# A change to a kernel

A Trainium2 kernel in raw Bass. Each change is traced through the code before it is run; then its result is given, and at the end why.

## The inputs

From the reference program:

~~~python
D_MODEL = 2048
BATCH = 1
SEQ = 256
DEPTH = 1
CHUNK = 64
N_MIXERS = 4
CONV_KERNEL = 31
LN_EPS = 1e-5
RWKV_HEAD_DIM = 64
RWKV_HEADS = D_MODEL // RWKV_HEAD_DIM
DECAY_LORA = 96
AAA_LORA = 96
GATE_LORA = 256
GN_EPS = 64e-5
SHORT_KERNEL = 3
FOX_HEAD_DIM = 128
FOX_HEADS = D_MODEL // FOX_HEAD_DIM
Q_BLOCK = 128
D_FF = 4 * D_MODEL
RMS_EPS = 1e-6
D_MIX = D_MODEL
D_POOL = D_MIX // 2
POOL_WINDOWS = (2, 4, 8, 16)
N_POOL_GROUPS = len(POOL_WINDOWS)
POOL_GROUP = D_POOL // N_POOL_GROUPS
D_ATTN = D_MIX - D_POOL
N_HEADS = 8
HEAD_DIM = D_ATTN // N_HEADS
IDX_HEADS = 16
IDX_DIM = 64
INDEXER_SCALE = (IDX_HEADS * IDX_DIM) ** -0.5
MAX_TOPK = 256
N_BUCKETS = 32
MAX_DISTANCE = 128
PEER_HEADS = 8
PEER_KEYS = 128
N_EXPERTS = PEER_KEYS * PEER_KEYS
PEER_QDIM = 256
PEER_HALF = PEER_QDIM // 2
PEER_TOPK = 16
PEER_CHUNK = 128
ALPHA = (2 * DEPTH) ** 0.25
BETA = (8 * DEPTH) ** -0.25
NEG_INF = -1e30
D_IN = sum(SPLIT_SIZES)
_drawn_inputs = setup_inputs
def setup_inputs(seed=0):
    out = dict(first_inputs(seed))
    for name, value in second_inputs(seed + 1).items():
        if name != "x":
            out[name + "_2"] = value
    return out
def setup_inputs(seed=0):
    import zlib
    import numpy as np
    out = dict(_drawn_inputs(seed))
    spreads = {}
    factors = {'norm1_g': 3.041,
     'cc_b_in': 3.117,
     'cc_ln_g': 2.944,
     'cc_ln_b': 3.298,
     'ln2_b_2': 2.79,
     'norm2_g': 3.358,
     'cc_dw_b': 3.354,
     'cc_b_out': 3.996}
    for name, (base, spread) in spreads.items():
        noise = np.random.default_rng([zlib.crc32(name.encode()), seed]).standard_normal(out[name].shape)
        drawn = base * np.exp(spread * noise) if base else spread * noise
        out[name] = __import__('jax').numpy.asarray(drawn.astype(out[name].dtype))
    for name, factor in factors.items():
        out[name] = (out[name] * factor).astype(out[name].dtype)
    return out
~~~

## The kernel

This version passes the check below. Parts that the changes do not touch are left out, as marked.

~~~python
from contextlib import ExitStack
import concourse.bass as bass
from concourse import mybir
F32 = mybir.dt.float32
F32R = mybir.dt.float32r
U32 = mybir.dt.uint32
ACT = mybir.ActivationFunctionType
ALU = mybir.AluOpType
AX = mybir.AxisListType.X
P = 128
TOK = 256
NT = TOK // P
D = 2048
KT = D // P
# ... lines 15 to 54 left out
TO_MEAN = -KT / SHIFT_TILES
CHUNKS = ((0, 2), (2, 4), (4, 8), (8, 12), (12, 16))
# ... lines 57 to 62 left out
def build(nc, a, out):
    with ExitStack() as ctx:
# ... lines 65 to 74 left out
        X = at("X", o_x, [P, KT, TOK])
        T = at("T", o_t, [P, KT, TOK])
        fold = T[:, KT - 4:KT]
        A = at("A", o_ah, [P, 2, KT, TOK], F32R)
        assert o_al == o_ah + KT * TOK * 4
        A_hi, A_lo = A[:, 0], A[:, 1]
# ... lines 81 to 85 left out
        VT = at("VT", o, [P, V_END]); o += V_END * 4
        dwT = at("dwT", o, [P, KT, 32]); o += KT * 32 * 4
# ... lines 88 to 103 left out
        Z = at("Z", o_z, [P, KT, TOK])
        B = at("B", o_z + 16 * KB, [P, 2, KT, TOK], F32R)
# ... lines 106 to 111 left out
        tile_sum = at("tile_sum", o_z + 56 * KB, [P, TOK])
        rstd2 = at("rstd2", o_z + 57 * KB, [P, TOK])
        xsq = at("xsq", o_z + 58 * KB, [P, 4, TOK])
        proj = at("proj", o_z, [P, 40, TOK])
        wt = at("wt", o_z + 48 * KB, [P, KT, 144])
# ... lines 117 to 131 left out
        qh = at("qh", o_z, [P, KT, TOK])
        hnat = at("hnat", o_z + 16 * KB, [P, NT, D])
        s_sc = (at("s_sc0", o_z + 32 * KB, [P, KT, KEYS]), at("s_sc1", o_z + 40 * KB, [P, KT, KEYS]))
# ... lines 135 to 178 left out
        rows_raw = at("rows_raw", o_raw, [P, RING // 2, D])
        def row(t, j):
            if j < RING // 2:
                return rows_split[:, j, :]
            return (rows_raw if t else rows_act)[:, j - RING // 2, :]
        part_row = {**{f"s{j}": rows_split[:, j, :] for j in range(4)}, **{f"r{j}": rows_raw[:, j, :] for j in range(4)},
                    "x1": at("row_x1", o_z + 40 * KB, [P, D])[:], "x2": at("row_x2", o_z + 56 * KB, [P, D])[:],
                    "x3": at("row_x3", o_z + 16 * KB, [P, D])[:], "x4": at("row_x4", o_z + 24 * KB, [P, D])[:]}
        def last_use(name):
            return TOK // 2 + HALF + max(n for n, used in enumerate(PART_ROWS) if used == name)
        wmat = at("wmat", base, [P, NT * PARTS, KEYS, PART])
        hot = at("hot", o_z, [P, 2, 2, 4, KEYS])
        v_bytes = DENSE * 4
        v_hi = (at("v_hi0", o_z + 34 * KB + V_SLOTS * v_bytes, [P, DENSE], F32R), at("v_hi1", o_z, [P, DENSE], F32R))
        g_lo = at("g_lo", o_z + v_bytes, [P, 2, NT, P], F32R)
        assert v_bytes + 2 * KB <= 8 * KB
        rest = at("rest", o_z + 8 * KB, [P, NT, REST])
        g_hi = at("g_hi", o_z + 8 * KB + NT * REST * 4, [P, 2, NT, P], F32R)
        assert 8 * KB + NT * REST * 4 + 2 * KB <= 16 * KB - 1536
        vrows = at("vrows", o_z + 16 * KB, [P, RING, REST])
        assert RING * REST * 4 <= 18 * KB
        v_raw = at("v_raw", o_z + 34 * KB, [P, V_SLOTS, DENSE])
        v_lo = at("v_lo", o_z + 34 * KB, [P, V_SLOTS, DENSE], F32R)
        assert 34 * KB + (V_SLOTS + 1) * v_bytes <= 64 * KB
        gb = (at("gain", base, [P, D]), at("shift2", base + 16 * KB, [P, D]))
        y = at("y", base + 48 * KB, [P, NT, D])
        def psum(name):
# ... lines 206 to 211 stand in the diff
            return [sem(n) for n in names]
        raw_in = sems(*[f"raw_in{c}" for c in range(4)])
        hi_done, lo_done = sems("hi_done", "lo_done")
        sub_used = sem("sub_used")
        bank_done = sems(*[f"bank_done{m}" for m in range(4)])
        bank_free = sems(*[f"bank_free{m}" for m in range(4)])
        passed = sem("passed")
        consts_in, cst2_in, rows_in = sems("consts_in", "cst2_in", "rows_in")
        part_in = sems(*[f"part_in{c}" for c in range(4)])
        xsq_ok, xsc_ok = sems("xsq_ok", "xsc_ok")
        xadd_ok, ssq_ok, sum_ok, proj_ok = sems("xadd_ok", "ssq_ok", "sum_ok", "proj_ok")
        vt_ps, vt_ok, x_ps, x_ok = sems("vt_ps", "vt_ok", "x_ps", "x_ok")
        rbB_ok, brow_ps, brow_ok, brow_out = sems("rbB_ok", "brow_ps", "brow_ok", "brow_out")
        conv_step, dve_step, diag_ok, taps_ps = sems("conv_step", "dve_step", "diag_ok", "taps_ps")
        rsq_ok, hidh_ok, hid_ok = sems("rsq_ok", "hidh_ok", "hid_ok")
        NORMS = ("rms1", "lnc", "rms2", "rms3", "ln1")
        n_mean, n_meansb, n_cent, n_sq, n_var, n_eps, n_root, n_out, n_hi, n_op = (
            {n: sem(f"{n}_{what}") for n in NORMS if n[0] == "l" or what in ("out", "hi", "op")
             or n != "rms1" and what in ("mean", "sq", "eps", "root")}
            for what in ("mean", "meansb", "cent", "sq", "var", "eps", "root", "out", "hi", "op"))
        silu_ok, warm_xeps_ok = sems("silu_ok", "warm_xeps_ok")
        fold_ok, relu_ok = sems("fold_ok", "relu_ok")
        wt_in, wt2_ok, poolw_in, BT_in, tail_ps, tail_ok = sems("wt_in", "wt2_ok", "poolw_in", "BT_in", "tail_ps", "tail_ok")
        pooled_ok, pool_ps, pm_ok, pm_hi, mix_op = sems("pooled_ok", "pool_ps", "pm_ok", "pm_hi", "mix_op")
        idx_ps, idx_rel, idx_acc = sems("idx_ps", "idx_rel", "idx_acc")
        v_ps, v_ok, lg_ps, lg_ok, cen_ok, exp_ok, prob_ok = sems(
# ... lines 238 to 248 left out
        half_ok, half_ps = n_hi["ln1"], n_op["ln1"]
# ... lines 250 to 275 left out
        def _(sp):
# ... lines 277 to 314 left out
            for g in range(1, 4):
                G = G_QRY + g
# ... lines 317 to 344 left out
        def _(pool):
            def low_weights(first, end):
                with pool.Fori(first, end) as G:
                    for s in range(SUBS):
                        pool.wait_ge(hi_done, G * SUBS + (s + 1))
                        nc.gpsimd.tensor_tensor(w_lo[:, s % 4], raw[:, s // 2, 2 * (s % 2):2 * (s % 2) + 2, :],
                                                w_hi[:, s % 4].bitcast(F32), ALU.subtract).then_inc(lo_done, 1)
            def centred_and_summed():
# ... lines 353 to 359 left out
                for n, (first, end, other) in enumerate(((0, 4, 4), (0, 4, 8), (0, 2, 2), (0, 1, 1))):
                    pool.wait_ge(n_sq["lnc"], min(n + 2, 3))
                    pool.wait_ge(n_cent["lnc"], 4 + n)
                    nc.gpsimd.tensor_tensor(T[:, first:end, :], T[:, first:end, :], T[:, other:other + end - first, :], ALU.add
# ... lines 364 to 429 left out
        def _(pe):
            def group(hi, lo, G, ready, base, step, order, hooks, both=None):
                for s in range(SUBS):
# ... lines 433 to 436 left out
                    for m in range(4):
                        if s == 0:
                            pe.wait_ge(bank_free[m], G + 1)
                        for k in range(2):
# ... lines 441 to 443 left out
                            if both is not None:
                                nc.tensor.matmul(bank[m][:].rearrange("p (s t) -> p s t", s=2), wh, both[:, :, kt, :],
                                                 start=(kt == 0), stop=False)
                                last = nc.tensor.matmul(bank[m][:, TOK:2 * TOK], wl, hi[:, kt, :], start=False,
                                                        stop=(kt == KT - 1))
# ... lines 449 to 451 left out
                            last = nc.tensor.matmul(dst, wl, hi[:, kt, :], start=False, stop=(kt == KT - 1))
# ... lines 453 to 461 left out
            def mean_of_sum(ready, value, done):
                pe.wait_ge(ready, value)
                nc.tensor.matmul(misc[0][:, 0:TOK], ones, tile_sum[:], start=True, stop=True).then_inc(done, 1)
# ... lines 465 to 471 left out
            def turn_taps():
                pe.wait_ge(rows_in, 32)
                pe.wait_ge(n_out["rms1"], KT)
# ... lines 475 to 484 left out
            for r in range(KT // 2):
# ... lines 486 to 490 left out
            for r in range(KT // 2):
# ... lines 492 to 500 left out
            groups(A_hi, A_lo, G_IN, 1, n_op["rms1"], order=swap, hooks={6: turn_taps})
            pe.wait_ge(vt_ok, 2)
            pe.wait_ge(n_out["rms1"], KT)
# ... lines 504 to 525 left out
            with pe.Fori(1, 7) as g:
                group(A_hi, A_lo, g, n_op["rms1"], 0, 1, swap, {1: lambda: taps(g - 1)})
            group(A_hi, A_lo, 7, n_op["rms1"], 0, 1, swap, {1: lambda: taps(6), 2: first_tiles})
# ... lines 529 to 538 left out
            for k in (12, 13):
                add_to(bank[1], T, k, start=k == 12)
            pe.wait_ge(n_cent["lnc"], 8)
            add_to(bank[1], T, 0)
# ... lines 543 to 547 left out
            for k in (14, 15):
                last = add_to(bank[1], T, k, stop=k == 15)
            last.then_inc(n_var["lnc"], 1)
            groups(B_hi, B_lo, G_OUT, 4, n_op["lnc"], both=B)
            groups(A_hi, A_lo, G_MLP, 4, n_op["rms2"], step=2, both=A)
            mean_of_sum(ssq_ok, KT, n_mean["rms2"])
            groups(B_hi, B_lo, G_MLP + 4, 4, hid_ok, step=2, both=B)
            with pe.Fori(1, 4) as q:
                groups(A_hi, A_lo, q * 8 + G_MLP, 4, n_op["rms2"], step=2, both=A)
                groups(B_hi, B_lo, q * 8 + (G_MLP + 4), 4, hid_ok, base=q * KT, step=2, both=B)
            def project(i, hooks={}):
                groups(A_hi, A_lo, G_PROJ + i, 1, n_op["rms3"], step=2, hooks=hooks)
# ... lines 560 to 570 left out
            project(0, {7: lambda: mean_of_sum(ssq_ok, 2 * KT, n_mean["rms3"])})
            project(1)
            def tail_columns():
                pe.wait_ge(wt2_ok, 1)
                pe.wait_ge(n_out["rms3"], 2 * KT)
                for k in range(KT):
                    nc.tensor.matmul(misc[0][:, 0:TOK], wt[:, k, 0:P], X[:, k, :], start=(k == 0), stop=(k == KT - 1))
                for t in range(NT):
                    for k in range(KT):
                        last = nc.tensor.matmul(misc[1][:, t * 16:t * 16 + 16], X[:, k, t * P:(t + 1) * P],
                                                wt[:, k, P:P + 16], start=(k == 0), stop=(k == KT - 1))
# ... lines 582 to 661 left out
            groups(A_hi, A_lo, G_MIX, 3, mix_op, both=A)
            groups(A_hi, A_lo, G_MIX + 3, 1, mix_op, hooks={2: first_sum}, both=A)
            def rest_sum(m):
                pe.wait_ge(bank_free[m], G_QRY + 1)
                return nc.tensor.matmul(misc[2][:, 0:TOK], ones, X[:, SHIFT_TILES + m, :], start=(m == 0), stop=(m == 3))
            def rest_squares(m):
                pe.wait_ge(n_sq["ln1"], 3 + m + 1)
                return nc.tensor.matmul(misc[1][:, 0:TOK], ones, T[:, SHIFT_TILES + m, :], start=False, stop=(m == 3))
            pe.wait_ge(sum_ok, SHIFT_TILES + 1)
            for k in range(2):
                nc.tensor.matmul(misc[1][:, 0:TOK], ones, T[:, k, :], start=(k == 0), stop=False)
# ... lines 673 to 684 left out
            def tokens_turned(first):
                for r in range(first, first + 4):
                    if r >= 4:
                        pe.wait_ge(hn_ok, r - 3)
                    for i in range(4):
                        t, k = r // 4, 4 * (r % 4) + i
                        last = nc.tensor.transpose(misc[r % 4][:, i * P:(i + 1) * P], X[:, k, t * P:(t + 1) * P], ident)
# ... lines 692 to 715 left out
            def first_queries(*tiles):
                for m in tiles:
                    pe.wait_ge(bank_free[m], G_QRY + 1)
                for k in range(KT):
                    pe.wait_ge(n_out["ln1"], 2 * (k // 2) + 2)
                    pe.wait_ge(raw_in[k // 4], (G_QRY + 9) * 16)
                    for m in tiles:
                        last = nc.tensor.matmul(bank[m][:, 0:TOK], raw[:, k // 4, k % 4, m * P:(m + 1) * P], X[:, k, :],
                                                start=(k == 0), stop=(k == KT - 1))
                        if m == 3 and k % 2 and k < KT - 1:
                            last.then_inc(sub_used, 1)
                        if k == KT - 1:
                            last.then_inc(bank_done[m], 1)
            def queries(G, hooks):
                for s in range(SUBS):
# ... lines 731 to 734 left out
                    for m in range(4):
                        if s == 0:
                            pe.wait_ge(bank_free[m], G + 1)
                        for k in range(2):
                            kt = 2 * s + k
                            last = nc.tensor.matmul(bank[m][:, 0:TOK],
                                                    raw[:, s // 2, 2 * (s % 2) + k, m * P:(m + 1) * P],
                                                    X[:, kt, :], start=(kt == 0), stop=(kt == KT - 1))
# ... lines 743 to 859 left out
        def _(act):
            def round_sub(G, s, raw_count):
                act.wait_ge(raw_in[s // 2], raw_count)
                if s >= 4:
                    act.wait_ge(sub_used, G * 7 + (s - 3))
                elif s == 3:
                    if not (isinstance(G, int) and G == 0):
                        act.wait_ge(bank_done[3], G)
                elif not (isinstance(G, int) and G == 0):
                    act.wait_ge(sub_used, G * 7 + (s - 2))
                nc.scalar.copy(w_hi[:, s % 4], raw[:, s // 2, 2 * (s % 2):2 * (s % 2) + 2, :]).then_inc(hi_done, 1)
            def ahead(G, now, then, last=False, middle=None, first=3):
                for s in range(first, SUBS):
                    round_sub(G, s, now)
                if middle:
                    middle()
                if not last:
                    for s in range(3):
                        round_sub(G + 1, s, then)
            def landed(G):
                return (G + 9) * 16
            def squares(n, src, first, end):
                nc.scalar.activation(T[:, first:end, :], src[:, first:end, :], ACT.Square).then_inc(n_sq[n], 1)
            def first_mean(n, ps, out):
                act.wait_ge(n_mean[n], 1)
                nc.scalar.mul(out, ps, TO_MEAN).then_inc(n_meansb[n], 1)
            def rest_of_mean(n, ps, pair):
                act.wait_ge(n_mean[n], 2)
                nc.scalar.mul(pair[:, 0, :], ps, -1.0).then_inc(n_meansb[n], 1)
                nc.scalar.activation(pair[:, 1, :], ps, ACT.Square).then_inc(n_meansb[n], 1)
            def take_root(n):
                act.wait_ge(n_eps[n], 1)
                nc.scalar.activation(root[:], rstd[:], ACT.Sqrt).then_inc(n_root[n], 1)
            def rms_tiles(n, g, base):
# ... lines 894 to 900 stand in the diff
            VEC = (("norm1_g", V_N1), ("norm2_g", V_N2), ("final_g", V_FIN), ("cc_b_in", V_BV), ("cc_dw_b", V_DWB),
                   ("cc_ln_g", V_LNG), ("cc_ln_b", V_LNB), ("cc_b_out", V_BOUT), ("ln1_g", V_L1G),
                   ("ln1_b", V_L1B), ("pool_scale", V_PSC))
            for name, col in VEC:
                v = a[name].rearrange("(r c) -> r c", c=P) if name == "final_g" else a[name][0].rearrange("(r c) -> r c", c=P)
                act.dma_start(vrow[col % P:col % P + v.shape[0], col // P, :], v).then_inc(
                    consts_in, 16)
            act.dma_start(rb[:], a["rel_bias"]).then_inc(rows_in, 16)
            act.dma_start(dwn[0:4 * TAPS, :], a["cc_dw"][0].rearrange("j (c n) -> (j c) n", c=4)).then_inc(rows_in, 16)
            def load_table(function, n):
                nc.scalar.activation(warm[:, n:n + 1], warm[:, 7:8], function)
            act.wait_ge(warm_xeps_ok, 1)
            load_table(ACT.Sqrt, 0)
            for c in range(4):
                act.wait_ge(part_in[c], 16)
                nc.scalar.activation(T[:, 2 * c:2 * c + 2, :], xnat[:, 0, 512 * c:512 * c + 512].rearrange("p (k n) -> p k n", k=2),
                                     ACT.Square, accum_out=xstat[:, 0, c:c + 1]).then_inc(xsq_ok, 1)
            act.wait_ge(warm_xeps_ok, 2)
            nc.scalar.activation(xstat[:, :, 6], xstat[:, :, 5], ACT.Sqrt).then_inc(xsq_ok, 1)
            for r in range(8):
                if r == 3:
                    act.wait_ge(vt_ps, 1)
                    nc.scalar.copy(VT[:], bank[0][:, 0:V_END]).then_inc(vt_ok, 1)
                act.wait_ge(x_ps, r + 1)
                nc.scalar.copy(X[:, 2 * r:2 * r + 2, :], x_banks[r][:].rearrange("p (k t) -> p k t", k=2)).then_inc(x_ok, 1)
            for s in range(2):
                round_sub(0, s, 32)
            for r in range(8):
                if r == 2:
                    round_sub(0, 2, 32)
                act.wait_ge(n_out["rms1"], 2 * r + 2)
                nc.scalar.copy(A_hi[:, 2 * r:2 * r + 2, :], T[:, 2 * r:2 * r + 2, :]).then_inc(n_hi["rms1"], 1)
# ... lines 933 to 938 left out
            def sigmoids(g):
                for i in range(2):
# ... lines 941 to 943 left out
                    nc.scalar.activation(sig[:, i, :], bank[i][:, 0:TOK], ACT.Sigmoid,
                                         bias=VT[:, bass.ds(V_BG + i + 2 * g, 1)]).then_inc(bank_free[i], 1)
            def gates(g):
                sigmoids(g)
                if not (isinstance(g, int) and g == 0):
                    act.wait_ge(taps_ps, 2 * g)
                    act.sem_inc(passed, 1)
                tap_diagonals(g, range(PE_TAPS))
            def taps_in():
                act.wait_ge(vt_ps, 2)
                nc.scalar.copy(dwT[:, :, 0:TAPS].rearrange("p (c b) j -> p b c j", c=4),
                               misc[3][:, 0:16 * TAPS].rearrange("p (b j c) -> p b c j", b=4, c=4)).then_inc(vt_ok, 1)
            ahead(0, 32, 64, middle=taps_in)
            act.wait_ge(vt_ok, 2)
            gates(0)
            for h in range(HEADS):
                act.wait_ge(brow_ps, h + 1)
                nc.scalar.copy(brow[:, h, :], misc[h % 4][:, 0:384]).then_inc(brow_ok, 1)
            act.wait_ge(brow_ok, HEADS)
            act.dma_start(scratch.rearrange("(h p x) -> p h x", p=P, x=384), brow[:]).then_inc(brow_out, 16)
            with act.Fori(1, 7) as g:
                ahead(g, (g + 1) * 32, (g + 2) * 32)
                gates(g)
            for s in range(3, SUBS):
                round_sub(7, s, 8 * 32)
                if s == 3:
                    act.wait_ge(taps_ps, 14)
                tap_diagonals(7, range(LAST_TAPS)[(s - 3) * LAST_TAPS // 5:(s - 2) * LAST_TAPS // 5])
                if s == 5:
                    first_mean("lnc", misc[2][:, TOK:2 * TOK], mean_sb[:])
# ... lines 974 to 979 stand in the diff
                squares("lnc", Z, 4 * p, 4 * p + 4)
            act.wait_ge(n_cent["lnc"], 4)
            squares("lnc", Z, 12, 14)
            act.wait_ge(conv_step, 7 * CONV_STEPS + LAST_STEPS)
            squares("lnc", Z, 14, 16)
            rest_of_mean("lnc", bank[0][:, 0:TOK], sig)
# ... lines 986 to 991 stand in the diff
                                         scale=VT[:, V_LNG + k:V_LNG + k + 1]).then_inc(silu_ok, 1)
                act.wait_ge(silu_ok, end)
                nc.scalar.copy(B_hi[:, first:end, :], T[:, first:end, :]).then_inc(n_hi["lnc"], 1)
            MORE = 7
            def four_more(G):
                for s in range(3, MORE):
# ... lines 998 to 1004 stand in the diff
                for m in range(4):
                    act.wait_ge(bank_done[m], G + 1)
                    act.sem_inc(passed, 1)
                    nc.scalar.copy(fold[:, m, :], bank[m][:, TOK:2 * TOK]).then_inc(fold_ok, 1)
            def mlp_in(q):
                for g in range(4):
                    G = q * 8 + (G_MLP + g)
                    ahead(G, landed(G), landed(G + 1), first=MORE if isinstance(q, int) and q == 0 and g == 0 else 3)
                    fold_banks(G)
                    for m in range(4):
                        act.wait_ge(bank_free[m], G + 2)
                        nc.scalar.activation(relu[:, m, :], sq[:, m, :], ACT.Relu).then_inc(relu_ok, 1)
                    for m in range(4):
                        act.wait_ge(relu_ok, q * 16 + (4 * g + m + 1))
                        nc.scalar.activation(B_hi[:, 4 * g + m, :], relu[:, m, :], ACT.Square).then_inc(hidh_ok, 1)
                    act.wait_ge(hidh_ok, q * 16 + (4 * g + 4))
            def mlp_out(q):
                with act.Fori(0, 4) as g:
                    G = q * 8 + g + (G_MLP + 4)
                    ahead(G, landed(G), landed(G + 1))
                    fold_banks(G)
            mlp_in(0)
            take_root("rms2")
            mlp_out(0)
            with act.Fori(1, 3) as q:
                mlp_in(q)
                mlp_out(q)
            mlp_in(3)
            for g in range(4):
                G = G_MLP + 28 + g
                ahead(G, landed(G), landed(G + 1), first=MORE if g else 3)
                fold_banks(G)
                four_more(G + 1)
                rms_tiles("rms3", g, KT)
            def small_weights():
                take_root("rms3")
                act.wait_ge(n_op["rms3"], KT)
# ... lines 1042 to 1052 left out
            def keys_twice():
                act.wait_ge(wt_in, 64)
                nc.scalar.copy(wt[:, :, 0:64], wt[:, :, 64:128]).then_inc(wt2_ok, 1)
            def tail():
                act.wait_ge(tail_ps, 1)
                act.wait_ge(n_op["rms3"], KT)
                nc.scalar.copy(kidx[:], misc[0][:, 0:TOK]).then_inc(tail_ok, 1)
# ... lines 1060 to 1067 left out
            def pool_scaled():
                for g in range(4):
                    act.wait_ge(pool_ps, g + 1)
                    for o in range(2):
                        nc.scalar.mul(proj[:, 2 * g + o, :], misc[g][:, o * TOK:(o + 1) * TOK],
                                      VT[:, V_PSC + 2 * g + o:V_PSC + 2 * g + o + 1]).then_inc(pm_ok, 1)
# ... lines 1074 to 1076 left out
            def values(i):
                for kb in range(NT):
                    act.wait_ge(v_ps, 2 * i + kb + 1)
                    nc.scalar.copy(vnat[:, kb, 512 * i:512 * i + 512], misc[2 + kb][:]).then_inc(v_ok, 1)
            def turned(b, before):
                for r in range(2 * (b + 1)):
                    act.wait_ge(pT_ps, before + r + 1)
                    nc.scalar.copy(pT[b][:, 4 * r:4 * r + 4, :], misc[r][:].rearrange("p (i q) -> p i q", i=4)
# ... lines 1085 to 1091 left out
            for i in range(10):
                G = G_PROJ + i
                ahead(G, landed(G), landed(G + 1), middle=middles.get(i), first=3 if i else MORE)
# ... lines 1095 to 1098 left out
            for p in range(2):
                act.wait_ge(pm_ok, 4 * p + 4)
                nc.scalar.copy(A_hi[:, 4 * p:4 * p + 4, :], proj[:, 4 * p:4 * p + 4, :]).then_inc(pm_hi, 1)
            values(1)
            for n, (b, i) in enumerate(((1, 0), (0, 0), (1, 1), (0, 1))):
                act.wait_ge(att_ps, n + 1)
                nc.scalar.copy(A_hi[:, 8 + 4 * i:12 + 4 * i, b * P:(b + 1) * P],
                               misc[n][:].rearrange("p (i q) -> p i q", i=4)).then_inc(att_hi, 1)
            load_table(ACT.Sqrt, 3)
            with act.Fori(G_MIX, G_QRY - 1) as G:
                ahead(G, landed(G), landed(G + 1))
            act.dma_start(subk[:], a["peer_subkeys"][0].rearrange("i k d -> k i d")).then_inc(subk_in, 16)
            for s in range(3, SUBS):
                round_sub(G_QRY - 1, s, landed(G_QRY - 1))
                if s == 4:
                    first_mean("ln1", misc[0][:, 0:TOK], misc[0][:, TOK:2 * TOK])
                if s > 4:
                    act.wait_ge(n_cent["ln1"], s - 4)
                    squares("ln1", X, 4 * (s - 5), 4 * (s - 4))
            for m in range(4):
                act.wait_ge(bank_free[m], G_QRY + 1)
                squares("ln1", X, SHIFT_TILES + m, SHIFT_TILES + m + 1)
            rest_of_mean("ln1", misc[2][:, 0:TOK], shift)
            take_root("ln1")
            def query_out(g, m):
                act.wait_ge(bank_done[m], G_QRY + g + 1)
                nc.scalar.copy(qh[:, 4 * g + m, :], bank[m][:, 0:TOK]).then_inc(bank_free[m], 1)
            def scores(src, t, first, n):
                nc.scalar.copy(s_sc[t][:, first:first + n, :], src[:, 0:n * P].rearrange("p (i k) -> p i k", i=n)
# ... lines 1128 to 1136 left out
            def tokens_out(first):
                for r in range(first, first + 4):
                    act.wait_ge(hn_ps, r + 1)
                    nc.scalar.copy(hnat[:, r // 4, 512 * (r % 4):512 * (r % 4) + 512], misc[r % 4][:]).then_inc(hn_ok, 1)
# ... lines 1141 to 1143 left out
            nc.scalar.copy(subT[:], misc[3][:, 0:2 * P].rearrange("p (i k) -> p i k", i=2)).then_inc(subT_ok, 1)
# ... lines 1145 to 1173 left out
            def weights_out(t, q, r, h):
                act.wait_ge(quad_ps, 2 * r + (h + 8 * q + 32 * t + 3))
                act.sem_inc(passed, 1)
                nc.scalar.copy(wmat[:, t * PARTS + q, :, bass.ds(8 * r + 4 * h, 4)].rearrange("p i n -> p n i"),
# ... lines 1178 to 1191 left out
            def part_coefT(q):
                act.wait_ge(coefT_ps, 2 + q)
                nc.scalar.copy(coefT[:, 1, q * PART:(q + 1) * PART], misc[2][:, 0:PART]).then_inc(coefT_ok, 1)
            def part_tokens_out(q):
                for c in range(4):
                    act.wait_ge(hn_ps, 8 + 4 * q + c + 1)
                    nc.scalar.copy(hpart[q % 2][:, 512 * c:512 * c + 512], (bank[2], misc[1])[c % 2][:]).then_inc(hn_ok, 1)
            def keys_out(t):
                act.wait_ge(keyT_ps, t + 1)
                nc.scalar.mul(neg_key[:], misc[t][:, 0:2 * P].rearrange("p (s n) -> p s n", s=2), -1.0).then_inc(key_neg_ok, 1)
                if t:
                    nc.scalar.copy(keyT[:], misc[t][:, 0:2 * P].rearrange("p (s n) -> p s n", s=2)).then_inc(keyT_ok, 1)
# ... lines 1204 to 1207 left out
            def value_high(R, u, cols):
# ... lines 1209 to 1211 left out
                nc.scalar.copy(v_hi[u % 2][:, cols], v_raw[:, u, cols]).then_inc(vhi_ok, 1)
            def weights_high(R, u):
                act.wait_ge(piece_used, 12 * R + (3 * u + 3))
                nc.scalar.copy(g_hi[:, u % 2].rearrange("p t (q n) -> p (t q) n", q=PARTS),
                               wmat[:, :, bass.ds(4 * R + u, 1), :].rearrange("p t o n -> p t (o n)")).then_inc(ghi_ok, 1)
            act.wait_ge(eid_ok, CHOSEN.index((0, 3)) + 1)
            nc.scalar.copy(pick[:].rearrange("p q (b n) -> p q b n", b=PARTS), ident.rearrange("p (q n) -> p q n", q=PARTS)
# ... lines 1219 to 1224 left out
            nc.scalar.copy(coefT[:, 0, :], misc[2][:, 0:P]).then_inc(coefT_ok, 1)
# ... lines 1226 to 1267 left out
            nc.scalar.copy(coef[:, 1, :], misc[3][:, 0:P]).then_inc(coefT_ok, 1)
# ... lines 1269 to 1278 left out
        def _(dve):
# ... lines 1280 to 1283 left out
            def normalise(n, src, sums, pair, scaled, low):
                def less_rest(c):
                    first, end = CHUNKS[c]
                    tiles = src[:, first:end, :]
                    step(V.tensor_tensor(tiles, tiles, over_tiles(pair[:, 0, :], end - first), ALU.add))
                dve.wait_ge(n_meansb[n], 3)
                less_rest(0)
                dve.wait_ge(n_var[n], 1)
                V.scalar_tensor_tensor(rstd[:], sums[:, 0:TOK], LN_EPS, pair[:, 1, :], ALU.add, ALU.subtract
                                       ).then_inc(n_eps[n], 1)
                less_rest(1)
                dve.wait_ge(n_root[n], 1)
                step(V.reciprocal(rstd[:], root[:]))
                scaled(0)
                scaled(1)
                for c in range(2, len(CHUNKS)):
                    less_rest(c)
                    low(c - 2)
                    scaled(c)
                for c in range(len(CHUNKS) - 2, len(CHUNKS)):
                    low(c)
            def reciprocal_root(n, ps, eps, done):
                dve.wait_ge(done, 1)
                V.tensor_scalar(rstd[:], ps[:, 0:TOK], eps, None, ALU.add).then_inc(n_eps[n], 1)
                dve.wait_ge(n_root[n], 1)
                step(V.reciprocal(rstd[:], root[:]))
            def low_part(n, c, src, hi, lo):
                first, end = CHUNKS[c]
                dve.wait_ge(n_hi[n], c + 1)
                V.tensor_tensor(lo[:, first:end, :], src[:, first:end, :], hi[:, first:end, :].bitcast(F32), ALU.subtract
                                ).then_inc(n_op[n], (end - first) // 2)
# ... lines 1315 to 1333 stand in the diff
            step(V.memset(upad[:, :, 0:PAD], 0.0), hold=False)
            for c in range(4):
                dve.wait_ge(part_in[c], 16)
                x1 = xnat[:, 1, 512 * c:512 * c + 512]
                V.tensor_tensor_reduce(out=T[:, 8 + 2 * c:10 + 2 * c, :].rearrange("p k n -> p (k n)"), in0=x1, in1=x1, scale=1.0,
                                       scalar=0.0, op0=ALU.mult, op1=ALU.add, accum_out=xstat[:, 1, c:c + 1]
                                       ).then_inc(xsq_ok, 1)
            dve.wait_ge(xsq_ok, 4 * NT)
            step(V.tensor_reduce(xstat[:, :, 4], xstat[:, :, 0:4], AX, ALU.add))
            V.tensor_scalar(xstat[:, :, 5], xstat[:, :, 4], 1.0 / D, RMS_EPS, ALU.mult, ALU.add).then_inc(warm_xeps_ok, 1)
            dve.wait_ge(xsq_ok, 4 * NT + 1)
            step(V.reciprocal(xstat[:, :, 7], xstat[:, :, 6]))
            for half in range(2):
                cols = slice(half * D // 2, (half + 1) * D // 2)
                for t in range(NT):
                    V.tensor_scalar(xsc[:, t, cols], xnat[:, t, cols], xstat[:, t, 7:8], None, ALU.mult).then_inc(xsc_ok, 1)
            dve.wait_ge(vt_ok, 1)
            def low_pair(r):
                dve.wait_ge(n_hi["rms1"], r + 1)
                V.tensor_tensor(A_lo[:, 2 * r:2 * r + 2, :], T[:, 2 * r:2 * r + 2, :],
                                A_hi[:, 2 * r:2 * r + 2, :].bitcast(F32), ALU.subtract).then_inc(n_op["rms1"], 1)
            for r in range(8):
                dve.wait_ge(x_ps, r + 9)
                for i in range(2):
                    k = 2 * r + i
                    V.tensor_scalar(T[:, k, :], misc[r % 4][:, i * TOK:(i + 1) * TOK], VT[:, V_N1 + k:V_N1 + k + 1],
                                    None, ALU.mult).then_inc(n_out["rms1"], 1)
# ... lines 1361 to 1371 left out
            def convolve(g, first, steps, mean_out=False):
                for i in range(2):
                    dve.wait_ge(bank_done[2 + i], g + 1)
                    dve.wait_ge(bank_free[i], g + 2)
                    V.scalar_tensor_tensor(upad[:, i, PAD:PAD + TOK], bank[2 + i][:, 0:TOK],
                                           VT[:, bass.ds(V_BV + i + 2 * g, 1)], sig[:, i, :], ALU.add, ALU.mult
                                           ).then_inc(bank_free[2 + i], 1)
                for n in range(steps):
# ... lines 1380 to 1382 left out
                    if n < 2:
                        dve.wait_ge(bank_free[2 + i], g + 2)
                        V.tensor_scalar(partial, upad[:, i, j:j + TOK], tap(g, i, j),
                                        VT[:, bass.ds(V_DWB + i + 2 * g, 1)], ALU.mult, ALU.add
# ... lines 1387 to 1392 left out
                    elif j < TAPS:
                        V.scalar_tensor_tensor(z if j == TAPS - 1 else partial, upad[:, i, j:j + TOK], tap(g, i, j),
                                               partial, ALU.mult, ALU.add).then_inc(conv_step, 1)
# ... lines 1396 to 1407 left out
            def conv_scaled(c):
                first, end = CHUNKS[c]
                V.tensor_tensor(Z[:, first:end, :], Z[:, first:end, :], over_tiles(rstd[:], end - first),
                                ALU.mult).then_inc(n_out["lnc"], 1)
            dve.wait_ge(brow_out, 16)
            normalise("lnc", Z, bank[1], sig, conv_scaled, lambda c: low_part("lnc", c, T, B_hi, B_lo))
            for g in range(4):
                for m in range(4):
                    k = 4 * g + m
                    dve.wait_ge(bank_done[m], G_OUT + g + 1)
                    step(V.tensor_tensor(X[:, k, :], bank[m][:, TOK:2 * TOK], X[:, k, :], ALU.add))
                    V.scalar_tensor_tensor(X[:, k, :], bank[m][:, 0:TOK], VT[:, V_BOUT + k:V_BOUT + k + 1], X[:, k, :],
# ... lines 1420 to 1427 left out
            def mlp_in(q):
                for g in range(4):
                    G = q * 8 + (G_MLP + g)
                    folded(q, G, g, 0)
                    for m in range(4):
                        dve.wait_ge(relu_ok, q * 16 + (4 * g + m + 1))
                        V.tensor_tensor(sq[:, m, :], relu[:, m, :], relu[:, m, :], ALU.mult).then_inc(rsq_ok, 1)
                    for m in range(4):
                        dve.wait_ge(rsq_ok, q * 16 + (4 * g + m + 5))
                        dve.wait_ge(hidh_ok, q * 16 + (4 * g + m + 1))
                        V.tensor_tensor(B_lo[:, 4 * g + m, :], sq[:, m, :], B_hi[:, 4 * g + m, :].bitcast(F32),
                                        ALU.subtract).then_inc(hid_ok, 1)
                    dve.wait_ge(hid_ok, q * 16 + (4 * g + 4))
            def mlp_out(q, last=False):
                for g in range(4):
                    G = q * 8 + (G_MLP + 4 + g)
                    folded(q, G, g, 1)
                    for m in range(4):
                        dve.wait_ge(bank_free[m], G + 2)
                        step(V.tensor_tensor(sq[:, m, :], sq[:, m, :], rstd2[:], ALU.mult), hold=False)
                    for m in range(4):
                        dve.wait_ge(dve_step, step.count - 3 + m)
                        V.tensor_tensor(X[:, 4 * g + m, :], sq[:, m, :], X[:, 4 * g + m, :], ALU.add
                                        ).then_inc(xadd_ok, 1)
                    dve.wait_ge(xadd_ok, q * 16 + (4 * g + 4))
                    if last:
                        rms_tiles("rms3", g, V_FIN, KT)
            mlp_in(0)
            reciprocal_root("rms2", misc[0], RMS_EPS, n_mean["rms2"])
            step(V.tensor_tensor(rstd2[:], rstd[:], rstd[:], ALU.mult))
# ... lines 1458 to 1461 left out
            def read_out(i):
                G, first = G_PROJ + i, 4 * PROJ_ORDER[i]
                for m in range(4):
                    dve.wait_ge(bank_done[m], G + 1)
                    V.tensor_tensor(proj[:, first + m, :], bank[m][:, 0:TOK], rstd[:], ALU.mult
# ... lines 1467 to 1470 left out
            def accumulate(b, heads, fill, before=0):
                nk = P * (b + 1)
                per = 512 // nk
                for i, h in enumerate(heads):
# ... lines 1475 to 1478 left out
                    V.scalar_tensor_tensor(score[:, 0:nk], misc[n % 4][:, (i % per) * nk:(i % per + 1) * nk],
                                           widx[:, b, h:h + 1], score[:, 0:nk] if before + i else causal(b),
                                           ALU.mult, ALU.add).then_inc(idx_acc, 1)
            def causal(b):
                return cst[:, C_CAUSAL + b * TOK:C_CAUSAL + b * TOK + P * (b + 1)]
            def keep_best(b):
# ... lines 1485 to 1491 left out
                step(V.tensor_scalar(keep[:, b, 0:nk], work[:, 0:nk], TAKEN / 2, NEG, ALU.is_gt, ALU.mult))
# ... lines 1493 to 1495 left out
            for k in range(KT):
                V.scalar_tensor_tensor(X[:, k, :], X[:, k, :], VT[:, V_FIN + k:V_FIN + k + 1], rstd[:],
                                       ALU.mult, ALU.mult).then_inc(n_out["rms3"], 1)
# ... lines 1499 to 1509 left out
            def window_mean(g):
# ... lines 1511 to 1516 left out
                step(V.tensor_tensor(pbuf[:, src, :, 16:16 + TOK], pbuf[:, src, :, 16:16 + TOK],
                                     over_tiles(cst[:, C_CNT + g * TOK:C_CNT + (g + 1) * TOK], 2), ALU.mult))
                return src
            def pooled(g, src):
                v = proj[:, 2 * g:2 * g + 2, :]
                V.tensor_tensor(v, pbuf[:, src, :, 16:16 + TOK], v, ALU.subtract).then_inc(pooled_ok, 1)
# ... lines 1523 to 1532 left out
            def softmax_in(b, fills):
                nk, l = P * (b + 1), L[b][:]
                per = 512 // nk
                for h in range(HEADS):
                    dve.wait_ge(lg_ps, fills + h // per + 1)
                    V.scalar_tensor_tensor(L[b][:, h, :], misc[h // per][:, (h % per) * nk:(h % per + 1) * nk],
                                           P ** -0.5, BT[:, h, TOK - nk:TOK], ALU.mult, ALU.add).then_inc(lg_ok, 1)
# ... lines 1540 to 1542 left out
                V.tensor_tensor(l, l, stat[:, 0, :].unsqueeze(2).broadcast_to([P, HEADS, nk]), ALU.subtract
                                ).then_inc(cen_ok, 1)
            def softmax_out(b):
# ... lines 1546 to 1549 left out
                V.tensor_tensor(l, l, stat[:, 1, :].unsqueeze(2).broadcast_to([P, HEADS, nk]), ALU.mult
# ... lines 1551 to 1558 left out
            for p in range(2):
                dve.wait_ge(pm_hi, p + 1)
                V.tensor_tensor(A_lo[:, 4 * p:4 * p + 4, :], proj[:, 4 * p:4 * p + 4, :],
                                A_hi[:, 4 * p:4 * p + 4, :].bitcast(F32), ALU.subtract).then_inc(mix_op, 2)
            for n, (b, i) in enumerate(((1, 0), (0, 0), (1, 1), (0, 1))):
                dve.wait_ge(att_hi, n + 1)
                hs = slice(8 + 4 * i, 12 + 4 * i)
                V.tensor_tensor(A_lo[:, hs, b * P:(b + 1) * P], misc[n][:].rearrange("p (i q) -> p i q", i=4),
                                A_hi[:, hs, b * P:(b + 1) * P].bitcast(F32), ALU.subtract).then_inc(att_lo, 1)
# ... lines 1568 to 1570 left out
            running, minus_mean = misc[3][:, 0:TOK], misc[0][:, TOK:2 * TOK]
            step(V.memset(running, 0.0))
            for g in range(3):
                for m in range(4):
                    dve.wait_ge(bank_done[m], g + (G_MIX + 1))
                    xk = X[:, 4 * g + m, :]
                    step(V.scalar_tensor_tensor(xk, xk, ALPHA, bank[m][:, TOK:2 * TOK], ALU.mult, ALU.add))
                    V.tensor_tensor(xk, bank[m][:, 0:TOK], xk, ALU.add).then_inc(bank_free[m], 1)
                for m in range(4):
# ... lines 1580 to 1583 left out
                    V.tensor_tensor(mix_sum[:] if k == SHIFT_TILES - 1 else running, X[:, k, :], running, ALU.add
                                    ).then_inc(sum_ok, 1)
            dve.wait_ge(n_meansb["ln1"], 1)
            for p in range(3):
                V.tensor_tensor(X[:, 4 * p:4 * p + 4, :], X[:, 4 * p:4 * p + 4, :], over_tiles(minus_mean, 4), ALU.add
                                ).then_inc(n_cent["ln1"], 1)
            step(V.scalar_tensor_tensor(X[:, SHIFT_TILES:KT, :], X[:, SHIFT_TILES:KT, :], ALPHA, over_tiles(minus_mean, 4),
                                        ALU.mult, ALU.add))
            dve.wait_ge(sum_ok, SHIFT_TILES)
            pairs = misc[3][:].rearrange("p (k t) -> p k t", k=2)
            for k in range(0, SHIFT_TILES, 2):
                dve.wait_ge(n_sq["ln1"], k // 4 + 1)
                two = T[:, k:k + 2, :]
# ... lines 1597 to 1600 left out
                else:
                    V.tensor_tensor(T[:, 0:2, :], two, pairs, ALU.add).then_inc(sum_ok, 1)
            for m in range(4):
                xk = X[:, SHIFT_TILES + m, :]
# ... lines 1605 to 1607 left out
            def mix_scaled(c):
                first, end = CHUNKS[c]
                step(V.tensor_tensor(X[:, first:end, :], X[:, first:end, :], over_tiles(rstd[:], end - first), ALU.mult))
                for k in range(first, end):
                    V.tensor_scalar(X[:, k, :], X[:, k, :], VT[:, V_L1G + k:V_L1G + k + 1],
                                    VT[:, V_L1B + k:V_L1B + k + 1], ALU.mult, ALU.add).then_inc(n_out["ln1"], 1)
            normalise("ln1", X, misc[1], shift, mix_scaled, lambda c: None)
# ... lines 1615 to 1624 left out
            def choose(t, g, *head):
# ... lines 1626 to 1645 left out
                for s in range(2):
                    oh = onehot[:, s, 0:16 * n].rearrange("p (h k) i -> p h k i", h=n)
                    step(V.tensor_tensor(oh, oh, pf[:, :, s, :].unsqueeze(2).broadcast_to(four), ALU.mult), hold=s)
                mine = slice(16 * first, 16 * (first + n))
                step(V.tensor_reduce(eijs[:, t, :, mine], onehot[:, :, 0:16 * n, :], AX, ALU.add))
                step(V.scalar_tensor_tensor(eidf[:, 0:16 * n], eijs[:, t, 0, mine], float(KEYS), eijs[:, t, 1, mine],
                                            ALU.mult, ALU.add))
                V.tensor_copy(eid[:, t, mine], eidf[:, 0:16 * n]).then_inc(eid_ok, 1)
                b3 = best[:, 0:16 * n].rearrange("p (h k) -> p h k", k=16)
                step(V.tensor_tensor(gate[:, t, mine].rearrange("p (h k) -> p h k", k=16), b3,
                                     b3[:, :, 0:1].broadcast_to([P, n, 16]), ALU.subtract))
            def gates(t):
# ... lines 1658 to 1661 left out
                step(V.tensor_tensor(g3, g3, gsum[:, t, :].unsqueeze(2).broadcast_to([P, PEER_HEADS, 16]), ALU.mult))
            rounds = SLOTS // RING
            def expert_dots(t, first, n):
                for r in range(first, first + n):
                    N = r + t * rounds
                    for j in range(RING):
                        dve.wait_ge(row_in[j], 16 * N + 16)
                        V.tensor_tensor_reduce(out=row(t, j), in0=row(t, j), in1=hnat[:, t, :], scale=1.0,
                                               scalar=0.0, op0=ALU.mult, op1=ALU.add,
# ... lines 1671 to 1673 left out
            def part_dots(q, first, n):
                dve.wait_ge(hn_ok, 9 + 4 * (q + 1))
                for i in range(q * SHARE + first, q * SHARE + first + n):
                    N = SLOTS + HALF + i
                    dve.wait_ge(row_in[i % RING], 16 * (N // RING) + 16)
                    V.tensor_tensor_reduce(out=part_row[PART_ROWS[i]], in0=part_row[PART_ROWS[i]], in1=hpart[q % 2][:],
                                           scale=1.0, scalar=0.0, op0=ALU.mult, op1=ALU.add,
                                           accum_out=dots[:, 1, HALF + i:HALF + i + 1]).then_inc(row_used, 1)
            def membership():
# ... lines 1683 to 1686 left out
                V.tensor_scalar(rest[:], hnat[:, :, DENSE:D], ALPHA, None, ALU.mult).then_inc(rest_ok, 1)
            def experts_to_parts():
                step(V.scalar_tensor_tensor(eid_half[:], eijs[:, 1, 0, HALF:SLOTS], float(KEYS), eijs[:, 1, 1, HALF:SLOTS],
                                            ALU.mult, ALU.add))
                dve.sem_inc(half_ok, 1)
            def of_members(col):
                return V.tensor_tensor(part_gate[:], bank[3][:, col:col + 256].rearrange("p (q b s) -> p q b s", q=PARTS, b=PARTS),
                                       member[:].unsqueeze(1).unsqueeze(3).broadcast_to([P, PARTS, PARTS, SHARE]), ALU.mult)
# ... lines 1695 to 1704 left out
            def one_hots(r):
                for h in range(2):
# ... lines 1707 to 1711 left out
                    for i in range(4):
                        V.tensor_scalar(hot[:, h, 0, i, :], iota,
                                        keyT[:, 0, bass.ds(8 * r + (4 * h + i), 1)],
                                        coefT[:, 1, bass.ds(8 * r + (4 * h + i), 1)],
                                        ALU.is_equal, ALU.mult).then_inc(oh_ok, 1)
            def coefficients(t, n):
                dve.wait_ge(gelu_ok, t + 1)
                V.tensor_tensor(coef[:, t, 0:n], gelu[:, t, 0:n], gate[:, t, 0:n], ALU.mult).then_inc(coef_ok, 1)
            def part_coefficients(q):
# ... lines 1721 to 1723 left out
                V.tensor_tensor(part_coef[:, HALF:SLOTS].rearrange("p (b s) -> p b s", b=PARTS), part_gate[:, q],
                                gelu[:, 1, mine].unsqueeze(1).broadcast_to([P, PARTS, SHARE]), ALU.mult).then_inc(coef_ok, 1)
            def value_low(R, u):
                dve.wait_ge(vhi_ok, 8 * R + (2 * u + 2))
                V.tensor_tensor(v_lo[:, u], v_raw[:, u], v_hi[u % 2][:].bitcast(F32),
                                ALU.subtract).then_inc(vlo_ok, 1)
            def weights_low(R, u):
                dve.wait_ge(ghi_ok, 4 * R + (u + 1))
                V.tensor_tensor(g_lo[:, u % 2].rearrange("p t (q n) -> p (t q) n", q=PARTS),
                                wmat[:, :, bass.ds(4 * R + u, 1), :].rearrange("p t o n -> p t (o n)"),
                                g_hi[:, u % 2].bitcast(F32).rearrange("p t (q n) -> p (t q) n", q=PARTS),
                                ALU.subtract).then_inc(glo_ok, 1)
            def gathered(R, t, u):
                N = R + NT * rounds
                for j in (2 * u, 2 * u + 1):
                    dve.wait_ge(row_in[j], 16 * N + 16)
                    dve.wait_ge(row_used, N * RING + (RING + j))
                    V.scalar_tensor_tensor(rest[:, t, :], vrows[:, j, :],
                                           coef[:, t, bass.ds((R - t * rounds) * RING + j, 1)],
                                           rest[:, t, :], ALU.mult, ALU.add).then_inc(row_used, 1)
# ... lines 1744 to 1823 left out
            def norm_out(t, half):
# ... lines 1825 to 1828 left out
                for c in range(2 * half, 2 * half + 2):
                    cols = slice(CUTS[c], CUTS[c + 1]) if c < PIECES else slice(DENSE, D)
                    src = acc[t][c][:, 0:cols.stop - cols.start] if c < PIECES else rest[:, t, :]
                    step(V.scalar_tensor_tensor(y[:, t, cols], src, f[:, 0:1], gb[0][:, cols], ALU.subtract, ALU.mult),
                         hold=c % 2)
                cols = slice(half * D // 2, (half + 1) * D // 2)
                V.scalar_tensor_tensor(y[:, t, cols], y[:, t, cols], f[:, 4:5], gb[1][:, cols],
                                       ALU.mult, ALU.add).then_inc(y_ok, 1)
# ... lines 1837 to 1886 left out
~~~

## The check

Each version is built for the chip and then run in the instruction-level simulator with its race detector on. The run must end, and the outputs must be finite and agree with the reference within bounds. A version can fail by a data race, a semaphore race, a deadlock, NaN or inf, wrong values, a read of memory that it has not written, or a refusal by the build. The simulator fills memory that was never written with NaN and refuses most reads of bytes that still belong to an earlier tile.

## Change 1, to the kernel above

~~~diff
--- before.py
+++ after.py
@@ -206,6 +206,7 @@
             return ctx.enter_context(nc.psum_tensor(name, [P, 512], F32))
         bank = [psum(f"bank{m}") for m in range(4)]
         misc = [psum(f"misc{m}") for m in range(4)]
+        gained = [misc[1 + m // 2][:, (m % 2) * TOK:(m % 2 + 1) * TOK] for m in range(4)]
         x_banks = misc + bank[1:4] + bank[0:1]
         scratch = nc.dram_tensor("bias_rows", [HEADS * P * 384], F32).ap()
         def sems(*names):
@@ -894,7 +895,7 @@
                 for m in range(4):
                     k = 4 * g + m
                     act.wait_ge(n_out[n], k + 1)
-                    nc.scalar.copy(A_hi[:, k, :], T[:, k, :]).then_inc(n_hi[n], 1)
+                    nc.scalar.copy(A_hi[:, k, :], gained[m]).then_inc(n_hi[n], 1)
                     if base + k >= 4:
                         act.wait_ge(ssq_ok, base + k - 3)
                     nc.scalar.activation(xsq[:, m, :], X[:, k, :], ACT.Square).then_inc(n_sq[n], 1)
@@ -974,6 +975,7 @@
             for s in range(3):
                 round_sub(8, s, landed(8))
             sigmoids(7)
+            round_sub(8, 3, landed(8))
             load_table(ACT.Sqrt, 1)
             for p in range(3):
                 act.wait_ge(n_cent["lnc"], p + 1)
@@ -986,6 +988,9 @@
             take_root("lnc")
             load_table(ACT.Silu, 2)
             for c, (first, end) in enumerate(CHUNKS):
+                if c == len(CHUNKS) - 1:
+                    for s in range(4, 6):
+                        round_sub(8, s, landed(8))
                 act.wait_ge(n_out["lnc"], c + 1)
                 for k in range(first, end):
                     nc.scalar.activation(T[:, k, :], Z[:, k, :], ACT.Silu, bias=VT[:, V_LNB + k:V_LNB + k + 1],
@@ -998,7 +1003,7 @@
                     round_sub(G, s, landed(G))
             for g in range(4):
                 G = G_OUT + g
-                ahead(G, landed(G), landed(G + 1), first=MORE if g else 3)
+                ahead(G, landed(G), landed(G + 1), first=MORE if g else 6)
                 four_more(G + 1)
                 rms_tiles("rms2", g, 0)
             def fold_banks(G):
@@ -1315,19 +1320,22 @@
             def rms_tiles(n, g, gain, base):
                 for m in range(4):
                     k = 4 * g + m
-                    V.tensor_scalar(T[:, k, :], X[:, k, :], VT[:, gain + k:gain + k + 1], None, ALU.mult
+                    V.tensor_scalar(gained[m], X[:, k, :], VT[:, gain + k:gain + k + 1], None, ALU.mult
                                     ).then_inc(n_out[n], 1)
+                running = misc[3][:, 0:TOK]
                 for m in range(4):
                     k = 4 * g + m
                     dve.wait_ge(n_hi[n], k + 1)
-                    V.tensor_tensor(A_lo[:, k, :], T[:, k, :], A_hi[:, k, :].bitcast(F32), ALU.subtract
+                    V.tensor_tensor(A_lo[:, k, :], gained[m], A_hi[:, k, :].bitcast(F32), ALU.subtract
                                     ).then_inc(n_op[n], 1)
                     dve.wait_ge(n_sq[n], k + 1)
                     if k == 0:
-                        V.tensor_copy(tile_sum[:], xsq[:, m, :]).then_inc(ssq_ok, 1)
+                        V.tensor_copy(running, xsq[:, m, :]).then_inc(ssq_ok, 1)
                     else:
                         dve.wait_ge(ssq_ok, base + k)
-                        V.tensor_tensor(tile_sum[:], tile_sum[:], xsq[:, m, :], ALU.add).then_inc(ssq_ok, 1)
+                        V.tensor_tensor(tile_sum[:] if k == KT - 1 else running, xsq[:, m, :], running, ALU.add
+                                        ).then_inc(ssq_ok, 1)
+                dve.wait_ge(n_op[n], 4 * g + 4)
             dve.sem_inc(rsq_ok, 4)
             dve.sem_inc(row_used, RING)
             V.memset(warm[:], 1.0).then_inc(warm_xeps_ok, 1)
~~~

### Trace

1. Hunks in diff order.
 - PSUM names: `gained[0..3]` are misc[1] columns 0:256 and 256:512, then misc[2] columns 0:256 and 256:512. No new bank.
 - ACT `rms_tiles`: the copy into `A_hi[:, k, :]` reads `gained[m]` instead of `T[:, k, :]`.
 - ACT after `sigmoids(7)`: adds `round_sub(8, 3, landed(8))`.
 - ACT lnc chunk loop: before chunk c=4, adds `round_sub(8, 4)` and `round_sub(8, 5)`.
 - ACT G_OUT loop: `first=6` for g=0, was 3.
 - DVE `rms_tiles`: gains go to `gained[m]`, squares accumulate in `running` = misc[3][:, 0:256], `tile_sum` is written only at k=15, and a final wait on `n_op[n]` is added.

2. Are the weight rounds still in order? Group 8 runs 0, 1, 2, then 3, then 4, 5, then 6, 7 through `ahead(..., first=6)`. Each sub is rounded once and `hi_done` still rises in sub order. Counts agree.

3. Can `round_sub(8, 3)` block? It waits on raw_in[1] at landed(8)=272, which s=2 has already awaited since 2//2=1, and then `bank_done[3]` >= 8. ACT has finished all rounds of group 7 and `sigmoids(7)`. In the printed PE loop m=3 follows m=0..2 in the last sub, and the hooks of group 7 sit at s=1 and s=2. Slot w_hi[3] was last used by s=7 of group 7, which `bank_done[3]` = 8 covers. No cycle there.

4. Can subs 4 and 5 block before chunk 4? They need `sub_used` >= 57 and 58, so PE must finish subs 0 and 1 of group 8, that is, tiles 0 to 3 of B.
 - By then ACT has raised `n_hi["lnc"]` to 4.
 - DVE's `normalise` runs low(0) at c=2 (n_op=1) and low(1) at c=3 (n_op=2). These need n_hi 1 and 2.
 - Neither depends on ACT's chunk 4, and scaled(4) comes later on DVE.
 - bank_free reaches 9 through `sigmoids(7)` and the last `convolve`.
 - The Pool order between its lnc sums and the group 8 low parts stands in left-out lines. The printed Pool lnc waits are on `n_sq` and `n_cent`, both satisfied before this loop.
 The waits go forward on the printed lines.

5. Who held misc[1..3] before rms2? ACT's `first_mean` reads misc[2][:, 256:512] and raises `n_meansb`. DVE waits for `n_meansb` >= 3 inside `normalise`, long before `rms_tiles`. The taps' PSUM readers are in left-out lines. After rms3, `tail_columns` writes misc[1] only after `n_out["rms3"]` >= 32, and the last 16 of those come from DVE after the new wait `n_op` >= 16. `mean_of_sum` uses misc[0]. Other tenants are separated as far as printed.

6. Operands. DVE reads at most one PSUM tensor per instruction: `gained[m]` with SBUF `A_hi`, and `xsq` with `running`. All PSUM writes are F32, and no Pool or DMA access is added. The Trainium skill's PSUM page allows these. The operands are legal.

7. Same-address order in `gained`.
 - g=0, m=0: DVE writes columns 0:256 of misc[1] and raises n_out to 1. ACT waits for 1, copies, and raises n_hi to 1. DVE waits for n_hi 1, then subtracts.
 - g=1: DVE overwrites gained[0]. ACT's copy was covered by n_hi 1..4, and DVE's own read by `dve.wait_ge(n_op[n], 4)`.
 - g=3: the final wait is 16.
 The same bytes are ordered by those waits.

8. `running`: k=0 copies and ssq_ok=1. k=1 waits for 1. k=15 waits for 15 and writes `tile_sum`, ssq_ok=16. PE's `mean_of_sum(ssq_ok, KT, ...)` waits for 16. For rms3, base=16 gives waits 17..31, and the k=0 overwrite follows n_mean of rms2, which followed ssq_ok 16. ACT's `xsq` reuse still waits for ssq_ok base+k-3. Values are right.

9. Are different halves of one bank safe between engines? DVE issues four gain instructions with no wait between them: `V.tensor_scalar(gained[m], ...)` for m=0, 1, 2, 3. ACT's copy of gained[0] needs only `act.wait_ge(n_out[n], k + 1)`, that is 1. When n_out reaches 1, DVE goes on to write gained[1], columns 256:512 of misc[1], while ACT reads columns 0:256 of misc[1]. All 128 partitions are involved on both sides, hence the same quadrants. Nothing makes ACT wait for n_out=2, and nothing makes DVE wait for n_hi=1 before m=1.
 The Trainium skill's PSUM page says ACT and DVE must not access one bank and quadrant at the same time, disjoint columns included. It says the hardware does not arbitrate: reads return wrong data and writes are mostly dropped.

10. Does the overlap recur? At m=2, ACT may copy gained[2] while DVE writes gained[3] in misc[2]. In the second loop DVE reads gained[0] after n_hi=1, while ACT, after its Square, copies gained[1]. The latter is again misc[1], with no order. This repeats for g=0..3 in rms2 and rms3. Previously T was in SBUF, where no bank rule applied.

11. Does any line serialise the engines by bank? The added `n_op` wait acts only at the end of each g. For contrast, the printed attention copies let DVE read misc[n] after `att_hi` n+1, while ACT has moved on to misc[n+1], another bank. Here two tiles share a bank, so that separation is lost.

12. Weighing. The weight-round moves make progress and values are ordered by address. The one fault found is the unordered ACT and DVE use of misc[1] and misc[2], met at the first `rms_tiles("rms2", 0, ...)`. The remaining doubt is whether the race detector judges PSUM by bank or only by bytes. By bytes, every access is closed and the version would pass. Forecast: a PSUM bank conflict between DVE's write of gained[1] and ACT's read of gained[0].

Verdict before the run: it fails with a data race (chance of passing: 40 in 100).

### Result

The version failed with a data race.

~~~text
PsumBankConflict: PSUM bank conflict (core 0): Activation READ(misc1) and the earlier DVE WRITE(misc1) both use PSUM bank 5, partitions 0-31, and nothing orders them: the earlier instruction is DVE instruction #561 and engine Activation is only synchronized with DVE instructions through #560.
Prior Instruction I-12385 : DVE TensorScalarPtr out=[dt.float32@misc1_set+256:[[512, 128], [1, 256]]] in=[dt.float32@X_49_set+256:[[4096, 128], [1, 256]], dt.float32@VT_56_set+17:[[184, 128], [1, 1]]] op0=AluOpType.mult reverse0=False op1=AluOpType.bypass reverse1=False apply_transpose=False is_tensor_scalar_addr=False is_scalar_tensor_tensor=False is_tensor_tensor_scan=False negate_second_output=False  update:S[rms2_out]++1
Current Instruction I-8009 : ACT TensorCopy wait:S[rms2_out]>=1 out=[dt.float32r@A_51_set:[[8192, 128], [1, 256]]] in=[dt.float32@misc1_set:[[512, 128], [1, 256]]]  update:S[rms2_hi]++1
~~~

## Trying a fix

Step 9 found it. In bank 5 (misc1), DVE #561 writes gained[1] at +256 while ACT's rms2_hi copy reads gained[0]. Its wait, rms2_out>=1, covers DVE only through #560. Step 10's reverse overlap needs a wait too: DVE's low parts against ACT's later copies.

~~~diff
--- before.py
+++ after.py
@@ -895,5 +895,5 @@
                 for m in range(4):
                     k = 4 * g + m
-                    act.wait_ge(n_out[n], k + 1)
+                    act.wait_ge(n_out[n], 4 * g + 4)
                     nc.scalar.copy(A_hi[:, k, :], gained[m]).then_inc(n_hi[n], 1)
                     if base + k >= 4:
@@ -1326,5 +1326,5 @@
                 for m in range(4):
                     k = 4 * g + m
-                    dve.wait_ge(n_hi[n], k + 1)
+                    dve.wait_ge(n_hi[n], 4 * g + 4)
                     V.tensor_tensor(A_lo[:, k, :], gained[m], A_hi[:, k, :].bitcast(F32), ALU.subtract
                                     ).then_inc(n_op[n], 1)
~~~

Each group becomes four DVE writes, four ACT copies, then four DVE reads, so misc[1] and misc[2] have one engine at a time. No cycle arises: ACT's strictest ssq_ok wait before its last Square is base + 4g, reached in the previous group. misc[3] stays with DVE. The remaining risk is another tenant of these banks in left-out lines, or a fault in the moved weight rounds that this one hid. Chance of passing: 84 in 100.

The patched version passed the check.

The pass confirms that the group-wide waits satisfy the bank check; the patched version was not run on a chip. They cure the fault but order more than needed: each bank holds two tiles, so waits per pair would do. Given up is the overlap of ACT's misc[1] copies with DVE's misc[2] gains, and of DVE's misc[1] reads with ACT's misc[2] copies. The waits on `n_out` and `n_hi` were not tested separately.

## Why change 1 failed

The rule that decides the case is in the Trainium skill's PSUM page: two engines may not use one bank and quadrant at once, disjoint columns included. Before the change the gained tiles lay in `T`, in SBUF, where no bank rule applies, so a count per tile was enough.

By that page a chip can be harmed too when the two accesses overlap (not run): it raises `PSUM_COLLISION` and the colliding read mostly returns wrong data, while a write that collides only with a read, as here, landed intact.

The trace in hindsight. Step 9 decided it. Its close, that writes are mostly dropped, is too broad for this pair: the page adds that a write colliding only with a read landed intact, so the harm lies in ACT's read. Recounted: 272 for landed(8), 57 and 58 for `sub_used`, `n_op` 2 after two chunks, and ssq_ok waits 17 to 31 all hold. Steps 4 and 5 rested partly on left-out lines, the Pool order and the taps' readers; the patched version's pass removes those doubts only for the simulator. The result settles step 12's doubt: between two engines in PSUM, the detector judges by bank and partitions, not by bytes. The further overlaps in step 10 follow from the same layout; no run reported them, and the patched version orders them.

To carry over. When tiles that two engines use move from SBUF to PSUM, check each semaphore handoff by bank and quadrant: a per-tile count does not protect a neighbouring tile, or an accumulator, in the same bank.
